# A change to a kernel

A Trainium2 kernel in Tile. Each change is traced through the code before it is run; then its result is given, and at the end why.

## The inputs

From the reference program:

~~~python
D_MODEL = 2048
BATCH = 1
SEQ = 512
DEPTH = 1
CHUNK = 64
D_RWKV = D_MODEL // 2
D_HGRN = D_MODEL - D_RWKV
RWKV_HEAD = 64
RWKV_HEADS = D_RWKV // RWKV_HEAD
DECAY_RANK = max(32, int(round(1.8 * D_RWKV ** 0.5 / 32)) * 32)
A_RANK = max(32, int(round(1.8 * D_RWKV ** 0.5 / 32)) * 32)
VRES_RANK = max(32, int(round(1.3 * D_RWKV ** 0.5 / 32)) * 32)
HGRN_EXPAND = 128
HGRN_HEADS = D_HGRN // HGRN_EXPAND
HGRN_HEAD_V = D_HGRN // HGRN_HEADS
RWKV_COLS = 4 * D_RWKV + DECAY_RANK + A_RANK
HGRN_COLS = 4 * D_HGRN
IN_COLS = RWKV_COLS + HGRN_COLS
ALPHA = (2 * DEPTH) ** 0.25
BETA = (8 * DEPTH) ** -0.25
LN_EPS = 1e-5
GN_EPS = 64e-5
RMS_EPS = 1e-5
LB_FLOOR = 1e-30
kernel_name = "rwkv7_hgrn2_parallel_deepnorm"
~~~

The reference program's inputs, by name, type and shape:

~~~text
x: float32 [1, 512, 2048]
w_in: float32 [1, 2048, 8320]
shift_mu: float32 [1, 4224]
w_decay0: float32 [1, 1024]
w_decay_up: float32 [1, 64, 1024]
a0: float32 [1, 1024]
a_up: float32 [1, 64, 1024]
k_k: float32 [1, 1024]
k_a: float32 [1, 1024]
r_k: float32 [1, 1024]
ln_x_w: float32 [1, 1024]
ln_x_b: float32 [1, 1024]
v_mix0: float32 [0, 1024]
v_mix_down: float32 [0, 1024, 32]
v_mix_up: float32 [0, 32, 1024]
lb_logits: float32 [1, 1024]
g_norm_w: float32 [1, 1024]
w_out: float32 [1, 2048, 2048]
ln_w: float32 [1, 2048]
ln_b: float32 [1, 2048]
~~~

## The kernel

This version passes the check below.

~~~python
import math
import concourse.bass as bass
import concourse.tile as tile
from concourse import mybir
from concourse._compat import with_exitstack
F32 = mybir.dt.float32
F32R = mybir.dt.float32r
U8 = mybir.dt.uint8
AF = mybir.ActivationFunctionType
ALU = mybir.AluOpType
AX = mybir.AxisListType
PSUM = bass.MemoryType.PSUM
P = 128
T = 512
D = 2048
KT = D // P
DR = 1024
NPAIR = 8
NHEAD = 8
C = 64
NCH = T // C
LEVELS = (1, 2, 4, 8, 16, 32, 64)
DECAY = math.exp(-0.5)
ALPHA = 2.0 ** 0.25
LN_EPS = 1e-5
GN_EPS = 64e-5
RMS_EPS = 1e-5
HALF = 1024
PC_MU, PC_W0, PC_A0, PC_KK, PC_KA, PC_RK, PC_GW, PC_GB, PC_LB, PC_HW, NPC = (
    0, 33, 41, 49, 57, 65, 73, 81, 89, 97, 105)
def _order():
    o = [("w", 0)]
    for g in range(NPAIR // 2):
        for p in (2 * g, 2 * g + 1):
            o += [("k", p), ("r", p), ("v", p)]
            if g:
                o.append(("z", p - 2))
        o += [("q", 2 * g), ("f", 2 * g), ("g", 2 * g), ("i", g)]
        o += [("q", 2 * g + 1), ("f", 2 * g + 1), ("g", 2 * g + 1)]
    return o + [("z", NPAIR - 2), ("z", NPAIR - 1)]
SETS = {AF.Sigmoid: ("sigmoid",), AF.Tanh: ("exp", "sigmoid"), AF.Exp: ("exp",)}
class Plan:
    AFTER = {"pe": 0.2, "act": 0.145, "dve": 0.13, "pool": 0.06, "dma": 0.0, None: 0.1}
    TO_PE = 0.12
    LEAD = 0.05
    SLACK = 0.6
    EARLY = 0.1
    def __init__(self, room):
        self.clock = {"pe": 0.0, "dve": 0.0, "act": 0.0, "pool": 0.0, "dma": 0.0}
        self.table = None
        self.queues = []
        self.ready, self.busy = {}, {}
        self.room = room
        self.slots = {tag: [(0, 0.0)] * n for tag, n in room.items()}
        self.count, self.used = 0, {}
    def start(self, e, op):
        t = 0.0
        for r in op.reads:
            t = max(t, self.seen(r, e))
        for w in op.writes:
            x, by = self.busy.get(w, (0.0, e))
            if e != "pe" or by is None:
                t = max(t, x if by == e else x + self.AFTER[by])
        return t
    def seen(self, name, e):
        x, by = self.ready.get(name, (-1.0, None))
        if by == e == "pe":
            return x
        return x + self.AFTER[by] + (self.TO_PE if e == "pe" else 0.0)
    def best(self, op):
        c = []
        for e, cost, f in op.ways:
            if op.table and self.table not in op.table:
                cost += 1.3
            r = self.start(e, op)
            s = max(r, self.clock[e])
            c.append((s + cost, s, r, e, f))
        return min(c, key=lambda x: x[0])
    def issue(self, op, way=None):
        end, s, r, e, f = way or self.best(op)
        if e=="pe" and s>self.clock["pe"]+0.01:
            import sys
            self.lead=getattr(self,"lead",0)+s-self.clock["pe"]
        f()
        if op.table and self.table not in op.table:
            self.table = op.table[0]
        self.clock[e] = end
        self.count += 1
        for x in op.reads + op.writes:
            self.used[x] = self.count
        for w in op.writes:
            self.ready[w] = (end, e)
            self.busy[w] = (end, e)
        for x in op.reads:
            if self.busy.get(x, (0.0, e))[0] <= end:
                self.busy[x] = (end, e)
    def fetched(self, tile, size):
        self.clock["dma"] = max(self.clock["dma"], self.clock["pe"]) + size * 128 / 360e3
        self.ready[tile.tensor.name] = (self.clock["dma"] + 2.0, "dma")
    def queue(self):
        self.queues.append([])
        return self.queues[-1]
    def add(self, queue, gen):
        queue.append([gen, None, False])
    def free(self, tag, n=1):
        return len(self.slots[tag]) >= n
    def step(self, th):
        now = self.clock["pe"]
        gen, item, held = th
        if not held:
            item = next(gen, StopIteration)
            if item is StopIteration:
                th[0] = None
                return True
            th[1:] = item, True
        if callable(item):
            if not item():
                return False
        else:
            way = self.best(item)
            end, s, r, e, f = way
            if e == "pe":
                if r > now + self.LEAD:
                    return False
            elif s > now + self.SLACK or r > max(self.clock[e], now) + self.EARLY:
                return False
            self.issue(item, way)
        th[2] = False
        return True
    def pump(self):
        moved = False
        for q in self.queues:
            while q and self.step(q[0]):
                moved = True
                if q[0][0] is None:
                    q.pop(0)
        return moved
    def until(self, test):
        idle = 0
        while not test():
            if self.pump():
                idle = 0
            else:
                self.clock["pe"] += 0.05
                import sys
                f=sys._getframe(1)
                kk=(f.f_code.co_name,f.f_lineno)
                self.idle=getattr(self,"idle",{})
                self.idle[kk]=self.idle.get(kk,0)+0.05
                idle += 1
                if idle > 4000:
                    raise RuntimeError("no thread can go on")
    def run(self, gen):
        for item in gen:
            if callable(item):
                self.until(item)
            else:
                self.issue(item)
class Op:
    def __init__(self, ways, reads, writes, table=None):
        def key(ap):
            return getattr(ap, "tensor", ap).name
        self.ways, self.table = ways, table
        self.reads, self.writes = [key(a) for a in reads], [key(a) for a in writes]
@with_exitstack
def mixer_kernel(ctx, tc, x_t, x_r, w_all, par, up, ln_wb, consts, hmask, out):
    nc = tc.nc
    pe, sc_e, dve, pool = nc.tensor, nc.scalar, nc.vector, nc.gpsimd
    cpool = ctx.enter_context(tc.tile_pool(name="cpool", bufs=1))
    spool = ctx.enter_context(tc.tile_pool(name="spool", bufs=1))
    ppool = ctx.enter_context(tc.tile_pool(name="ppool", bufs=1, space=PSUM))
    dpool = ctx.enter_context(tc.tile_pool(name="dpool", bufs=1, space=bass.MemoryType.DRAM))
    ctx.enter_context(tc.manual_schedule())
    def LOG(*a):
        print(f"{plan.clock['pe']:7.1f}", *a, "   free", {k:len(plan.slots[k]) for k in ("t","q4","big","inv","g","mix","main","acc")})
    uid = [0]
    def nm(s):
        uid[0] += 1
        return f"{s}{uid[0]}"
    PBUFS = {"main": 4, "acc": 2, "mix": 2}
    BUFS = {"t": 16, "q4": 6, "big": 1, "inv": 2, "ia": 1, "g": 4, "wr": 2, "wh": 3, "wl": 3, "pf": 1,
            "pc": 4, "up": 1, "uph": 1, "mv": 4, "rs": 8, "scan": 2, "sm": 2, "ksq": 2, "tot": 2}
    plan = Plan({**BUFS, **PBUFS})
    tags = {}
    def st(tag, shape, dt=F32):
        return spool.tile(shape, dt, tag=tag, name=nm(tag), bufs=BUFS[tag])
    def take(tag, shape=(P, T), dt=F32):
        if not plan.free(tag):
            raise RuntimeError(f"no room: {tag}")
        slot = min(plan.slots[tag])
        plan.slots[tag].remove(slot)
        if tag in PBUFS:
            t = ppool.tile(list(shape), dt, tag=tag, name=nm(tag), bufs=PBUFS[tag])
        else:
            t = st(tag, list(shape), dt)
        name = t.tensor.name
        plan.busy[name] = (slot[1], None)
        tags[name] = tag
        return t
    def drop(*tiles):
        for t in tiles:
            name = t.tensor.name
            plan.slots[tags.pop(name)].append((plan.used.get(name, plan.count), plan.busy[name][0]))
    def room(**need):
        return lambda: all(plan.free(tag, n) for tag, n in need.items())
    def has(S, *names):
        return lambda: all(n in S for n in names)
    def landed(*tiles):
        names = [getattr(t, "tensor", t).name for t in tiles]
        def test():
            now = plan.clock["pe"] + plan.LEAD
            if not plan.free("mix") or min(plan.slots["mix"])[1] + 0.15 > now:
                return False
            return all(n in plan.ready and plan.seen(n, "pe") <= now for n in names)
        return test
    def size(ap):
        n = 1
        for s in ap.shape[1:]:
            n *= s
        return n
    def mm(o, l, r, start=True, stop=True, **kw):
        n = max(size(l), size(r), 32) / 600.0
        return Op([("pe", n / 4 if r.dtype == F32R else n,
                    lambda: pe.matmul(o, l, r, start=start, stop=stop, **kw))], [l, r], [o])
    def tr(o, i):
        return Op([("pe", 0.11, lambda: pe.transpose(o, i, ident))], [i], [o])
    def act_way(o, i, f, scale=1.0, bias=0.0):
        cost = 0.1 + size(o) * 0.00083
        if f == AF.Copy:
            return "act", cost, lambda: sc_e.activation(o, i, f, scale=scale)
        return "act", cost, lambda: sc_e.activation(o, i, f, scale=scale, bias=bias)
    def act(o, i, f, scale=1.0, bias=0.0):
        return Op([act_way(o, i, f, scale, bias)], [i], [o], SETS.get(f))
    def dve_op(reads, o, f, n=None, per=0.00105):
        return Op([("dve", 0.08 + (n or size(o)) * per, f)], reads, [o])
    def tt(o, a, b, f=ALU.mult):
        return dve_op([a, b], o, lambda: dve.tensor_tensor(o, a, b, f))
    def ts(o, a, s1, s2, f1, f2=None):
        if f2 is None:
            return dve_op([a], o, lambda: dve.tensor_scalar(o, a, s1, None, f1), per=0.0008)
        return dve_op([a], o, lambda: dve.tensor_scalar(o, a, s1, s2, f1, f2), per=0.0008)
    def stt(o, a, s, b, f1, f2):
        return dve_op([a, b], o, lambda: dve.scalar_tensor_tensor(o, a, s, b, f1, f2))
    def red(o, i):
        return dve_op([i], o, lambda: dve.tensor_reduce(o, i, AX.X, ALU.add), size(i))
    def cpred(o, m, i):
        return dve_op([i], o, lambda: dve.copy_predicated(o, m, i))
    def dtr(o, i):
        return dve_op([i], o, lambda: dve.transpose(o, i))
    def dve_tt_way(o, a, b, f=ALU.mult):
        return "dve", 0.08 + size(o) * 0.00105, lambda: dve.tensor_tensor(o, a, b, f)
    def pool_tt_way(o, a, b, f=ALU.mult):
        return "pool", 0.1 + size(o) * 0.0022, lambda: pool.tensor_tensor(o, a, b, f)
    def pool_tt(o, a, b, f):
        return Op([pool_tt_way(o, a, b, f)], [a, b], [o])
    def rsqrt(o, i):
        return Op([("pool", 0.2 + size(o) * 0.166,
                    lambda: pool.tensor_tensor(o, i, mhalf[:, : size(o)], ALU.pow))], [i], [o])
    def memset(o, v):
        return Op([("pool", 0.1, lambda: pool.memset(o, v))], [], [o])
    def copy(o, i, scale=1.0):
        if scale != 1.0:
            f = lambda: dve.tensor_scalar(o, i, scale, None, ALU.mult)
        else:
            f = lambda: dve.tensor_copy(o, i)
        return Op([act_way(o, i, AF.Copy, scale), ("dve", 0.08 + size(o) * 0.00105, f)], [i], [o])
    splits = plan.queue()
    evacs = plan.queue()
    def split(hi, lo, raw):
        yield act(hi, raw, AF.Copy)
        yield tt(lo, raw, hi.bitcast(F32), ALU.subtract)
    def wide(tag):
        return spool.tile([P, T], F32R, tag=tag, name=nm(tag), bufs=KT)
    xh, xl = [wide("xh") for _ in range(KT)], [wide("xl") for _ in range(KT)]
    raws, parts = {}, {}
    nload = w_all.shape[0]
    QT = HALF // 2
    def load(j):
        if j < nload:
            raws[j] = st("wr", [P, HALF])
            nc.sync.dma_start(raws[j], w_all[j])
            plan.fetched(raws[j], 4 * HALF)
    def ready(i, tags=("wh", "wl")):
        if i < 2 * nload and i not in parts:
            parts[i] = tuple(st(t, [P, QT], F32R) for t in tags)
            def run():
                yield from split(*parts[i], raws[i // 2][:, i % 2 * QT : i % 2 * QT + QT])
                if i % 2:
                    load(i // 2 + 2)
            plan.add(splits, run())
    def three(ps, lh, ll, rh, rl, first, last):
        n = size(rh)
        for i, (l, r) in enumerate(((lh, rh), (lh, rl), (ll, rh))):
            plan.clock["pe"] += n / 2370.0
            pe.matmul(ps, l, r, start=first and i == 0, stop=last and i == 2)
            plan.pump()
        if last:
            plan.ready[ps.tensor.name] = plan.busy[ps.tensor.name] = (plan.clock["pe"], "pe")
    def by_now(t):
        n = t.tensor.name
        return n in plan.ready and plan.seen(n, "pe") <= plan.clock["pe"] + plan.LEAD
    def part(i, width):
        ready(i)
        hi, lo = parts[i]
        plan.until(lambda: by_now(lo))
        return (hi.rearrange("p (k c) -> p k c", c=width), lo.rearrange("p (k c) -> p k c", c=width))
    def main_ps(tags=("main",)):
        def test():
            now = plan.clock["pe"]
            return [t for t in tags if plan.free(t) and min(plan.slots[t])[1] + 0.15 <= now]
        plan.until(test)
        return take(min(test(), key=lambda t: min(plan.slots[t])[1]))
    def proj(u, hook=None):
        ps = main_ps()
        for j in range(4):
            if hook:
                hook(j)
            hi, lo = part(4 * u + j, P)
            for kk in range(4):
                if kk == 1:
                    ready(4 * u + j + 1)
                if kk == 2:
                    ready(4 * u + j + 2)
                k = 4 * j + kk
                three(ps, hi[:, kk], lo[:, kk], xh[k], xl[k], k == 0, k == KT - 1)
        return ps
    def rows(q, width, lh, ll, fin, order=range(KT), hook=None, tags=("main",), early=None):
        pss = []
        per = QT // width
        for j in range(KT // per):
            if hook:
                hook(j)
            hi, lo = part(q + j, width)
            for t in range(4):
                if j == 0:
                    pss.append(main_ps(tags)[:, :width])
                if early:
                    for i in early[j][t - 1 : t]:
                        ready(q + i, ("t", "t") if i in IN_T else ("wh", "wl"))
                elif 0 < t < 3:
                    ready(q + j + t)
                sl = slice(t * P, t * P + P)
                for kk in range(per):
                    n = j * per + kk
                    k = order[n]
                    three(pss[t], lh[k][:, sl], ll[k][:, sl], hi[:, kk], lo[:, kk], n == 0, n == KT - 1)
                if j == KT // per - 1:
                    fin(t, pss[t])
    nunit = [0]
    def unit(n=1):
        u = nunit[0]
        nunit[0] += n
        return u
    cst = cpool.tile([P, 4 * P + T], F32, tag="cst", name="cst")
    ident = cst[:, 0:P]
    ones_blk = cst[:, P : 2 * P]
    ones_all = cst[:, 2 * P : 3 * P]
    mask_r = cst[:, 3 * P : 4 * P]
    reset = cst[:, 4 * P : 4 * P + T]
    ones_r = cpool.tile([P, P], F32R, tag="ones_r", name="ones_r")
    hm = cpool.tile([P, 64 * len(LEVELS)], U8, tag="hm", name="hm")
    pr = cpool.tile([P, NPC], F32, tag="pr", name="pr")
    om = cpool.tile([P, 33], F32, tag="om", name="om")
    half = cpool.tile([P, 8, 8], F32, tag="half", name="half")
    mhalf = cpool.tile([P, 8], F32, tag="mhalf", name="mhalf")
    lw = cpool.tile([P, 6, 8], F32, tag="lw", name="lw")
    olb, lbm = lw[:, 4], lw[:, 5]
    HW0, HA0, HKA, HRK, HGW, HGB, HHW, HOKA = range(8)
    def hcol(i, p):
        return half[:, i, p : p + 1]
    def pcol(base, p):
        return pr[:, base + p : base + p + 1]
    def constants():
        raw = st("ksq", [P, T])[:, : 64 * len(LEVELS)]
        for t, a in ((pr, par), (cst, consts), (raw, hmask)):
            nc.sync.dma_start(t, a)
            plan.fetched(t, 4 * size(t))
        yield ts(om, pr[:, PC_MU : PC_MU + 33], -1.0, 1.0, ALU.mult, ALU.add)
        for i, c in enumerate((PC_W0, PC_A0, PC_KA, PC_RK, PC_GW, PC_GB, PC_HW)):
            yield ts(half[:, i], pr[:, c : c + 8], 0.5, None, ALU.mult)
        yield ts(half[:, HOKA], half[:, HKA], -1.0, 1.0, ALU.mult, ALU.add)
        yield memset(mhalf, -0.5)
        yield dve_op([raw], hm, lambda: dve.tensor_copy(hm, raw))
        yield act(ones_r, ones_blk, AF.Copy)
    def lower_bounds():
        l = pr[:, PC_LB : PC_LB + 8]
        yield tt(lw[:, 0], l, l, ALU.max)
        yield tt(lw[:, 1], l, lw[:, 0], ALU.subtract)
        yield act(lw[:, 1], lw[:, 1], AF.Exp)
        yield dve_op([lw], lw, lambda: dve.reciprocal(lw[:, 2], lw[:, 1]), 8)
        yield tt(lw[:, 2], lw[:, 2], lw[:, 1])
        yield tt(lw[:, 3], lw[:, 2], lw[:, 2], ALU.subtract)
        yield ts(lw[:, 4], lw[:, 3], -1.0, 1.0, ALU.mult, ALU.add)
        yield ts(lw[:, 5], lw[:, 3], 1e-30, None, ALU.max)
    def chunks(t):
        return t.rearrange("p (c s) -> p c s", s=C)
    RESERVE = 4
    def evac_room(n=1):
        return lambda: plan.free("t", n + RESERVE)
    def shift(ps, col, put):
        def run():
            yield evac_room()
            t = take("t")
            yield act(t, ps, AF.Identity, scale=om[:, col : col + 1])
            yield stt(t[:, 1:], ps[:, : T - 1], pcol(PC_MU, col), t[:, 1:], ALU.mult, ALU.add)
            drop(ps)
            put(t)
        plan.add(evacs, run())
    gated = [None] * KT
    SPILL = (0, 1, 2, 3, 4, 5, 8, 9, 10, 11, 12, 13)
    spill = dpool.tile([len(SPILL), P, T], F32, tag="spill", name="spill")
    def put_gated(k, g):
        gated[k] = g
        if k in SPILL:
            nc.gpsimd.dma_start(spill[SPILL.index(k)], g)
            drop(g)
    scores = {}
    def rwkv_prep(S, p):
        yield room(t=3, q4=2, up=1, uph=1, pf=1, rs=1, ksq=1)
        upw = take("up", [P, 2, P])
        nc.sync.dma_start(upw, up[p])
        plan.fetched(upw, 8 * P)
        ar = take("q4", [P, NCH, 2 * C])
        bk = take("q4", [P, NCH, 2 * C])
        a, sg, kx2 = take("t"), take("t"), take("t")
        uph = take("uph", [P, 2, P], F32R)
        yield act(uph, upw, AF.Copy)
        for i, own in enumerate((slice(64, 128), slice(0, 64))):
            yield tt(uph[own, i], upw[own, i], uph[own, i].bitcast(F32), ALU.subtract)
        drop(upw)
        yield has(W, "wa")
        LOG("prep", p)
        for i, (o, xs, own, h) in enumerate(((sg, wah, slice(0, 64), HW0), (a, aah, slice(64, 128), HA0))):
            yield landed(uph, xs, wal)
            ps = take("mix")
            yield mm(ps, uph[:, i], xs, stop=False)
            yield mm(ps, uph[own, i], wal[own], start=False)
            yield act(o, ps, AF.Tanh, scale=0.5, bias=hcol(h, p))
            drop(ps)
        drop(uph)
        yield Op([act_way(sg, sg, AF.Identity, bias=1.0),
                  ("dve", 0.08 + T * 0.0008, lambda: dve.tensor_scalar(sg, sg, 1.0, None, ALU.add))], [sg], [sg])
        yield Op([("dve", 1.15, lambda: dve.tensor_tensor_scan(sg, reset, sg, 0.0, ALU.mult, ALU.add))],
                 [sg], [sg])
        pf = take("pf", [P, NCH, C + 1])
        yield memset(pf[:, :, 0:1], 1.0)
        yield has(S, "k")
        k = S["k"]
        yield act(kx2, k, AF.Identity, scale=pcol(PC_KK, p))
        yield landed(kx2)
        pss = take("mix")
        for j in range(4):
            yield tr(pss[:, j * P : j * P + P], kx2[:, j * P : j * P + P])
        sq = take("ksq")
        yield act(sq, pss, AF.Square)
        drop(pss)
        rs = take("rs", [P, 8])
        yield red(rs, sq.rearrange("p (i f) -> p i f", f=64))
        yield ts(rs, rs, 1e-24, None, ALU.max)
        yield rsqrt(rs, rs)
        rn = sq
        yield act(pf[:, :, 1:], chunks(sg), AF.Exp, scale=-DECAY / 2)
        yield act(sg, sg, AF.Exp, scale=DECAY / 2)
        pinv = sg
        S["pc"] = pc = take("pc", [P, NCH])
        yield copy(pc, pf[:, :, C])
        yield copy(rn.rearrange("p (i f) -> p i f", f=64), rs[:, :, None].to_broadcast([P, 8, 64]))
        yield landed(rn)
        psn = take("mix")
        for j in range(4):
            yield tr(psn[:, j * P : j * P + P], rn[:, j * P : j * P + P])
        kap = kx2
        yield tt(kap, kap, psn)
        drop(psn, rs, sq)
        yield tt(ar[:, :, :C], chunks(kap), pf[:, :, :C])
        yield stt(kap, a, 1.0, kap, ALU.add, ALU.mult)
        yield stt(bk[:, :, :C], chunks(kap), 0.5, chunks(pinv), ALU.mult, ALU.mult)
        yield ts(a, a, hcol(HKA, p), hcol(HOKA, p), ALU.mult, ALU.add)
        yield tt(k, k, a)
        yield tt(bk[:, :, C:], chunks(k), chunks(pinv))
        drop(a, kap, pinv)
        o = S["ot"] = take("t")
        S["o"] = o.rearrange("p (j f) -> p j f", f=P)
        yield has(S, "r")
        r = S["r"]
        yield tt(ar[:, :, C:], chunks(r), pf[:, :, 1:])
        drop(pf)
        yield stt(r, r, hcol(HRK, p), k, ALU.mult, ALU.mult)
        drop(k)
        S["ar"], S["bk"] = ar, bk
        odd = p % 2
        if odd == 0:
            yield room(big=1)
            scores[p // 2] = take("big", [P, 32, P])
        sc = scores[p // 2]
        for c4 in range(0, NCH, 4):
            pss = []
            for h in range(2):
                hs = slice(h * 64, h * 64 + 64)
                yield landed(bk, ar)
                ps = take("mix")
                pss.append(ps)
                for c in range(c4, c4 + 4):
                    yield mm(ps[:, (c - c4) * P : (c - c4 + 1) * P], bk[hs, c], ar[hs, c])
            for h in range(2):
                i0 = odd * 16 + h * NCH + c4
                yield tt(sc[:, i0 : i0 + 4], pss[h].rearrange("p (i f) -> p i f", f=P),
                         mask_r[:, None, :].to_broadcast([P, 4, P]))
                drop(pss[h])
        S["scored"] = True
        LOG("scored", p)
        yield has(S, "v")
        yield room(ksq=2)
        rh, rl = (take("ksq", [P, T], F32R) for _ in range(2))
        yield from split(rh, rl, r)
        yield landed(rh, rl, S["v"])
        psb = take("mix")
        yield mm(psb, ones_r, rh, stop=False)
        yield mm(psb, ones_r, rl, start=False)
        drop(rh, rl)
        yield tt(r, psb, S["v"])
        drop(psb)
        S["bv"] = r
        LOG("prepdone",p)
    def rwkv_invert(sc):
        yield room(inv=2)
        a_i = take("inv", [64, 32, 32])
        tmp = take("inv", [64, HALF])
        for q in range(2):
            qs = slice(32 * q, 32 * q + 32)
            yield dtr(a_i[qs], sc[qs, :, qs].rearrange("p i t -> p t i"))
        yield memset(a_i.rearrange("p t s -> p (t s)")[:, ::33], 1.0)
        for i in range(1, 31):
            n = 31 - i
            w = tmp[:, : n * i].rearrange("p (t c) -> p t c", c=i)
            yield tt(w, a_i[:, i + 1 :, i, None].to_broadcast([64, n, i]),
                     a_i[:, i, None, :i].to_broadcast([64, n, i]))
            yield tt(a_i[:, i + 1 :, :i], a_i[:, i + 1 :, :i], w, ALU.add)
        t11 = tmp[0:32].rearrange("p (s i) -> p s i", i=32)
        yield dtr(t11, a_i[0:32].rearrange("p t s -> p s t"))
        for q in (1, 0):
            qs = slice(32 * q, 32 * q + 32)
            yield dtr(sc[qs, :, qs].rearrange("p i t -> p t i"), a_i[qs])
        drop(a_i)
        yt = tmp[32:64].rearrange("p (i f) -> p i f", f=32)
        for i0 in (0, 16):
            yield landed(sc, tmp)
            pt = take("mix")
            py = pt.rearrange("p (i f) -> p i f", f=32)
            for i in range(i0, i0 + 16):
                yield mm(py[32:64, i - i0], sc[0:32, i, 32:64], t11[:, :, i])
            yield copy(yt[:, i0 : i0 + 16], py[32:64])
            drop(pt)
        for i0 in (0, 16):
            yield landed(sc, tmp)
            pt = take("mix")
            px = pt.rearrange("p (i f) -> p i f", f=32)
            for i in range(i0, i0 + 16):
                yield mm(px[0:32, i - i0], yt[:, i], sc[32:64, i, 32:64])
            yield copy(sc[0:32, i0 : i0 + 16, 32:64], px[0:32])
            drop(pt)
        drop(tmp)
    hc = [slice(64 * h, 64 * h + 64) for h in range(2)]
    def rwkv_scan(S, half, sc):
        yield has(S, "v")
        yield room(scan=1)
        pc, ar, bk, v = S["pc"], S["ar"], S["bk"], S["v"]
        o_all = S["o"]
        own = take("scan", [P, 8, P])
        zs, bts, bds, rt = [own[:, i] for i in range(3)], [own[:, 3], own[:, 4]], [own[:, 5], own[:, 6]], own[0:64, 7]
        zt = {}
        def turn(c):
            if c % 2 == 0:
                yield landed(v)
                pv = take("mix")
                yield tr(pv[:, :P], v[:, c * C : (c + 2) * C])
                for j in range(2):
                    zt[c + j] = zs[(c + j) % 3]
                    yield copy(zt[c + j][64:128], pv[64 * j : 64 * j + 64, :P])
                drop(pv)
            yield landed(bk)
            pb = take("mix")
            yield tr(pb[:, :P], bk[:, c])
            yield copy(bts[c % 2], pb[:, :P])
            drop(pb)
        yield from turn(0)
        bd = None
        for c in range(NCH):
            inst = [half * 16 + h * NCH + c for h in range(2)]
            z, bt = zt[c], bts[c % 2]
            yield lambda: plan.free("acc")
            px = take("acc")
            if c > 0:
                yield mm(px[:, :P], ar[:, c], bd)
            for h in range(2):
                yield mm(px[0:64, hc[h]], sc[64:128, inst[h], 0:64], z[64:128, hc[h]],
                         start=(c == 0), skip_group_check=True)
            yield copy(rt, px[0:64, :P], scale=-1.0)
            if c < NCH - 1:
                bn = bds[c % 2]
                if c == 0:
                    yield memset(bds[0], 0.0)
                    yield memset(bds[1], 0.0)
                else:
                    yield act(bn, bd, AF.Copy, scale=pc[:, c : c + 1])
                yield from turn(c + 1)
            yield landed(rt)
            psa = take("mix")
            for h in range(2):
                yield mm(psa[0:64, hc[h]], sc[0:64, inst[h], 0:64], rt[:, hc[h]])
            yield copy(z[0:64], psa[0:64, :P])
            drop(psa)
            if c < NCH - 1:
                yield landed(z, bt)
                pd = take("mix")
                yield mm(pd[:, :P], bt, z)
            for h in range(2):
                yield mm(px[64:128, hc[h]], sc[:, inst[h], 64:128], z[:, hc[h]],
                         start=(c == 0), skip_group_check=True)
            if c < NCH - 1:
                for h in range(2):
                    yield stt(bn[hc[h], hc[h]], pd[hc[h], hc[h]], pc[hc[h], c : c + 1],
                              bn[hc[h], hc[h]], ALU.mult, ALU.add)
                drop(pd)
                bd = bn
            yield copy(o_all[64 * (c % 2) : 64 * (c % 2) + 64, c // 2], px[64:128, :P])
            drop(px)
        drop(ar, bk, own, pc, v)
    def rwkv_finish(S, p):
        o_all = S["o"]
        yield room(sm=1, ksq=1)
        og = o_all.rearrange("p j (h i) -> p (j h) i", i=64)
        sm = take("sm", [P, 3, 8])
        sq = take("ksq", [P, 8, 64])
        yield red(sm[:, 0], og)
        yield ts(sm[:, 0], sm[:, 0], 1.0 / 64, None, ALU.mult)
        yield tt(og, og, sm[:, 0, :, None].to_broadcast([P, 8, 64]), ALU.subtract)
        yield act(sq, og, AF.Square)
        yield red(sm[:, 1], sq)
        yield ts(sm[:, 1], sm[:, 1], 1.0 / 64, GN_EPS, ALU.mult, ALU.add)
        yield rsqrt(sm[:, 2], sm[:, 1])
        yield tt(og, og, sm[:, 2, :, None].to_broadcast([P, 8, 64]))
        drop(sm, sq)
        yield has(S, "z", "bv")
        yield room(g=1, ksq=1)
        g = take("g")
        sz = take("ksq")
        z = S["z"]
        yield landed(o_all)
        po = take("mix")
        for j in range(4):
            yield tr(po[:, j * P : j * P + P], o_all[:, j])
        yield act(sz, z, AF.Tanh, scale=0.5)
        yield stt(g, po, hcol(HGW, p), S["bv"], ALU.mult, ALU.add)
        drop(po)
        yield stt(z, sz, 1.0, z, ALU.add, ALU.mult)
        yield stt(g, g, hcol(HGB, p), z, ALU.add, ALU.mult)
        drop(z, S["bv"], S["ot"], sz)
        put_gated(p, g)
        LOG("finish", p)
    def rwkv_group(SS, grp):
        yield lambda: all("scored" in S for S in SS)
        sc = scores[grp]
        LOG("invert", grp)
        yield from rwkv_invert(sc)
        LOG("scan",grp)
        done = []
        def run(S, half):
            yield from rwkv_scan(S, half, sc)
            done.append(half)
            LOG("scanned", grp, half)
            if len(done) == 2:
                drop(sc)
            plan.add(finishes, rwkv_finish(S, 2 * grp + half))
        for half in range(2):
            plan.add(scans[half], run(SS[half], half))
    def tiles(t):
        return t.rearrange("p (c t) -> p c t", t=P)
    def hgrn_head(S, h):
        yield has(S, "f", "q")
        yield room(t=1, q4=2, tot=2)
        q, f, k = S["q"], S["f"], S["k"]
        LOG("headstart", h)
        dt_ = take("t")
        dg = tiles(dt_)
        of = take("q4", [P, 6, P])
        qq = take("q4", [P, 4, 192])
        tots = [take("tot", [P, 256]) for _ in range(2)]
        yield copy(qq[:, :, :P], tiles(q))
        yield tt(q, q, f)
        yield copy(qq[:, :, P:], q.rearrange("p (c j two) -> p c j two", c=4, two=2)[:, :, :, 1])
        for c2 in range(2):
            yield landed(k, qq)
            pt = take("mix")
            ps = pt[:, :384].rearrange("p (c t) -> p c t", t=192)
            for c in range(2):
                cc = 2 * c2 + c
                yield mm(ps[:, c], k[:, cc * P : cc * P + P], qq[:, cc])
            d2 = dg[:, 2 * c2 : 2 * c2 + 2]
            yield tt(d2, ps[:, :, :P], ident[:, None, :].to_broadcast([P, 2, P]))
            yield cpred(d2.rearrange("p c (j two) -> p c j two", two=2)[:, :, :, 1],
                        hm[:, None, 0:64].to_broadcast([P, 2, 64]), ps[:, :, P:])
            drop(pt)
        drop(qq)
        tot = f
        for m, w in enumerate((2, 4, 8, 16, 32, 64, 128, 256)):
            hw = w // 2
            nb = T // w
            qv = q.rearrange("p (b two w) -> p b two w", two=2, w=hw)
            kv = k.rearrange("p (b two w) -> p b two w", two=2, w=hw)
            tv = tot[:, : T // hw].rearrange("p (b two) -> p b two", two=2)
            yield tt(qv[:, :, 1], qv[:, :, 1], tv[:, :, 0:1].to_broadcast([P, nb, hw]))
            yield tt(kv[:, :, 0], kv[:, :, 0], tv[:, :, 1:2].to_broadcast([P, nb, hw]))
            if w < 256:
                nt = tots[m % 2]
                yield tt(nt[:, :nb], tv[:, :, 0], tv[:, :, 1])
                tot = nt
            yield landed(q, k)
            ps = take("mix")
            if w <= 64:
                n = P - w
                for c in range(4):
                    yield mm(ps[:n, c * 64 : c * 64 + 64], k[:, c * P : c * P + n],
                             q[:, c * P : c * P + P].rearrange("p (b two w) -> p b two w", two=2, w=w)[:, :, 1])
                yield cpred(
                    dg.rearrange("p c (b two w) -> p c b two w", two=2, w=w)[:n, :, :, 1],
                    hm[:n, (m + 1) * 64 : (m + 2) * 64].rearrange("p (b w) -> p b w", w=w)[
                        :, None].to_broadcast([n, 4, 64 // w, w]),
                    ps[:n, :256].rearrange("p (c b w) -> p c b w", c=4, w=w))
            elif w == 128:
                for j in range(2):
                    yield mm(ps[:, j * P : j * P + P], k[:, 2 * j * P : 2 * j * P + P],
                             q[:, (2 * j + 1) * P : (2 * j + 2) * P])
                yield copy(of[:, 0:6:5], ps[:, : 2 * P].rearrange("p (j t) -> p j t", t=P))
            else:
                for j in range(2):
                    yield mm(ps[:, j * 256 : j * 256 + 256], k[:, j * P : j * P + P], q[:, 256:512])
                yield copy(of[:, 1:5], tiles(ps))
            drop(ps)
        drop(k, f, *tots)
        yield has(S, "i")
        yield room(g=1, rs=1)
        i_all = S["i"]
        hs = slice(h % 2 * P, h % 2 * P + P)
        yield landed(i_all, of, dg)
        po = take("mix")
        off = {(0, 1): 0, (0, 2): 1, (0, 3): 2, (1, 2): 3, (1, 3): 4, (2, 3): 5}
        for t in range(4):
            for s in range(t + 1):
                yield mm(po[:, t * P : t * P + P], dg[:, t] if s == t else of[:, off[(s, t)]],
                         i_all[:, s, hs], start=(s == 0), stop=(s == t))
        o2, g = q, take("g")
        yield act(o2, po, AF.Square)
        rs = take("rs", [P, 8])[:, :4]
        yield red(rs, tiles(o2))
        yield ts(rs, rs, 1.0 / P, 4.0 * RMS_EPS, ALU.mult, ALU.add)
        yield rsqrt(rs, rs)
        yield tt(tiles(o2), tiles(po), rs[:, :, None].to_broadcast([P, 4, P]))
        drop(po, of, dt_, rs)
        S["used"]()
        yield landed(o2)
        pn = take("mix")
        for j in range(4):
            yield tr(pn[:, j * P : j * P + P], o2[:, j * P : j * P + P])
        yield has(S, "g")
        yield stt(g, pn, hcol(HHW, h), S["g"], ALU.mult, ALU.mult)
        drop(S["g"], pn, o2)
        put_gated(8 + h, g)
        LOG("head", h)
    def silu2(ps, put):
        def run():
            yield evac_room()
            t = take("t")
            yield act(t, ps, AF.Tanh, scale=0.5)
            yield stt(t, t, 1.0, ps, ALU.add, ALU.mult)
            drop(ps)
            put(t)
        plan.add(evacs, run())
    def gates(ps, h, put):
        def run():
            yield evac_room(2)
            f, k = take("t"), take("t")
            yield act(f, ps, AF.Sigmoid)
            yield act(k, ps, AF.Sigmoid, scale=-1.0)
            drop(ps)
            yield ts(f, f, olb[:, h : h + 1], lbm[:, h : h + 1], ALU.mult, ALU.add)
            yield ts(k, k, olb[:, h : h + 1], None, ALU.mult)
            put(f, k)
        plan.add(evacs, run())
    scans = [plan.queue(), plan.queue()]
    groups, finishes, preps = plan.queue(), plan.queue(), plan.queue()
    heads = plan.queue()
    u0, u1 = unit(), unit()
    zero = take("q4", [P, T])
    pool.memset(zero, 0.0)
    warm = take("mix")
    for _ in range(3):
        pe.matmul(warm, zero[:, :P], zero)
    plan.clock["pe"] = 5.0
    plan.busy[warm.tensor.name] = (5.0, "pe")
    drop(zero, warm)
    def first(q, tag):
        if q >= 4:
            raw = take("g")
        elif q % 2 == 0:
            raws[q // 2] = st("wr", [P, HALF])
            raw = raws[q // 2][:, :QT]
        else:
            raw = raws[q // 2][:, QT:]
        nc.sync.dma_start(raw, w_all[q // 2, :, q % 2 * QT : q % 2 * QT + QT])
        plan.fetched(raw, 4 * QT)
        def run():
            parts[q] = tuple(st(t, [P, QT], F32R) for t in ((tag, tag) if tag else ("wh", "wl")))
            yield from split(*parts[q], raw)
            if q >= 4:
                drop(raw)
            elif q % 2:
                load(2 * u1 + 2 + q // 2)
        return run
    def token(k):
        raw = take("t")
        nc.sync.dma_start(raw, x_t[:, k])
        plan.fetched(raw, 4 * T)
        def run():
            yield from split(xh[k], xl[k], raw)
            drop(raw)
        return run
    plan.clock["dma"] = 0.7
    arrive = []
    def fetch(k):
        if k % 4 == 0:
            w0, w1 = first(4 * u0 + k // 4, None), first(4 * u1 + k // 4, "q4")
        x = token(k)
        arrive.append([w0, x, w1] if k % 4 == 0 else [x])
    for k in range(12):
        fetch(k)
    ps0, ps1 = main_ps(), main_ps()
    queued = 0
    for k in range(KT):
        while queued < min(k + 5, KT):
            for run in arrive[queued]:
                plan.add(splits, run())
            queued += 1
        if 2 <= k < 6:
            plan.until(room(t=1))
            fetch(k + 10)
        if k == 6:
            plan.add(evacs, constants())
        if k >= 13:
            ready(4 * u1 + k - 9)
        qs = (4 * u0 + k // 4, 4 * u1 + k // 4)
        plan.until(lambda: by_now(xl[k]) and all(q in parts and by_now(parts[q][1]) for q in qs))
        for ps, q in zip((ps0, ps1), qs):
            hi, lo = (a.rearrange("p (k c) -> p k c", c=P) for a in parts[q])
            three(ps, hi[:, k % 4], lo[:, k % 4], xh[k], xl[k], k == 0, k == KT - 1)
    wah, aah, wal = (cpool.tile([P, T], F32R, tag=n, name=n) for n in ("wah", "aah", "wal"))
    W = {}
    def put_wa(t):
        def run():
            f = take("t")
            lo, hi = slice(0, 64), slice(64, 128)
            yield act(f[lo], t[lo], AF.Tanh)
            yield act(f[hi], t[lo], AF.Tanh)
            yield act(wah, f, AF.Copy)
            yield tt(wal[lo], f[lo], wah[lo].bitcast(F32), ALU.subtract)
            yield copy(t[lo], t[hi])
            yield act(aah, t, AF.Copy)
            yield tt(wal[hi], t[hi], aah[hi].bitcast(F32), ALU.subtract)
            drop(t, f)
            W["wa"] = True
            yield from lower_bounds()
        plan.add(evacs, run())
    shift(ps0, 32, put_wa)
    gh, gl = [None] * KT, [None] * KT
    korder = list(range(6)) + list(range(8, 14)) + [14, 6, 15, 7]
    asked, whole = [], []
    def reload(n):
        while len(asked) < min(n, KT):
            k = korder[len(asked)]
            asked.append(k)
            if k in SPILL:
                plan.until(lambda: gated[k] is not None and plan.free("t", 1))
                gated[k] = take("t")
                nc.sync.dma_start(gated[k], spill[SPILL.index(k)])
                plan.fetched(gated[k], 4 * T)
    def split_gated(n):
        while len(whole) < min(n, KT):
            k = korder[len(whole)]
            reload(len(whole) + 5)
            plan.until(lambda: gated[k] is not None)
            gh[k], gl[k] = wide("xh"), wide("xl")
            plan.run(split(gh[k], gl[k], gated[k]))
            drop(gated[k])
            whole.append(k)
    def begin_out(j):
        reload(4)
        if j:
            split_gated(j)
    col0 = {"r": 0, "k": 8, "v": 16, "z": 24}
    SS = [{} for p in range(NPAIR)]
    HS = [{} for _ in range(NHEAD)]
    for name, j in _order()[1:]:
        if name == "i":
            ia = []
            def used(ia=ia):
                ia.append(None)
                if len(ia) == 3:
                    drop(ia[0])
            def fin(t, ps, ia=ia, j=j, used=used):
                def run():
                    if t == 0:
                        yield room(ia=1)
                        ia.append(take("ia", [P, 4, 2 * P]))
                    yield copy(ia[0][:, t], ps)
                    drop(ps)
                    if t == 3:
                        for S in HS[2 * j : 2 * j + 2]:
                            S.update(i=ia[0], used=used)
                plan.add(evacs, run())
            rows(4 * unit(2), 2 * P, xh, xl, fin)
            continue
        if name == "k":
            plan.add(preps, rwkv_prep(SS[j], j))
            if j % 2 == 1:
                plan.add(groups, rwkv_group(SS[j - 1 : j + 1], j // 2))
        if name == "q":
            plan.add(heads, hgrn_head(HS[j], j))
        LOG("          proj",name,j)
        if (name, j) == ("k", 0):
            ps = ps1
        else:
            ps = proj(unit(), begin_out if (name, j) == ("z", NPAIR - 1) else None)
        if name in col0:
            shift(ps, col0[name] + j, lambda t, S=SS[j], n=name: S.__setitem__(n, t))
        elif name == "f":
            gates(ps, j, lambda f, k, S=HS[j]: S.update(f=f, k=k))
        else:
            silu2(ps, lambda t, S=HS[j], n=name: S.__setitem__(n, t))
    earlies, norms = plan.queue(), plan.queue()
    stats = cpool.tile([P, 4, 5, 6], F32, tag="stats", name="stats")
    ys = [[None] * 4 for _ in range(4)]
    yt = []
    lnw = []
    POOL_COLS = (768, 768, 768, 576)
    blocks = [(0, 512), (512, 512), (1024, 512), (1536, 256), (1792, 256)]
    def row_out(t, b, ps, xr, last=True):
        c0, n = blocks[b]
        d, o = c0 // T, c0 % T
        if o == 0:
            ys[t][d] = yt[4 * t + d]
        y = ys[t][d][:, o : o + n]
        def run():
            yield stt(y, xr[:, o : o + n], ALPHA, ps, ALU.mult, ALU.add)
            drop(ps)
            if last:
                drop(xr)
        def rest():
            yield Op([("dve", 0.07 + n * 0.00105, lambda: dve.bn_stats(stats[:, t, b], y))], [y], [stats])
            c = max(c0, POOL_COLS[t])
            if c < c0 + n:
                yw, w = ys[t][d][:, c - d * T : o + n], lnw[0][:, 0, c : c0 + n]
                yield Op([dve_tt_way(yw, yw, w), pool_tt_way(yw, yw, w)], [yw, w], [yw])
        plan.add(evacs, run())
        plan.add(norms, rest())
    def residual(t, c0, n):
        xr = take("g")
        nc.sync.dma_start(xr, x_r[t, :, c0 : c0 + n])
        plan.fetched(xr, 4 * n)
        return xr
    xrs = {}
    def fin(t, ps, b):
        c0, n = blocks[b]
        if b == 0 and t == 0:
            for i in range(8):
                y2 = take("q4" if i < 6 else "inv", [P, 2, T])
                yt.extend((y2[:, 0], y2[:, 1]))
        row_out(t, b, ps, xrs[t], n == T)
    def ahead(j, b):
        if b == 0:
            split_gated(j + 2)
            if j == 8:
                plan.until(room(big=1))
                lnw.append(take("big", [P, 2, D]))
                nc.sync.dma_start(lnw[0], ln_wb[None].to_broadcast([P, 2, D]))
                plan.fetched(lnw[0], 8 * D)
        c0, n = blocks[b]
        t = j - (KT // 2 if n == T else 0) - 3
        if 0 <= t < 4:
            plan.until(room(g=1))
            xrs[t] = residual(t, c0, T)
    IN_T = (3, 4, 8, 9, 10, 11, 12, 13)
    early = ((2, 3, 4), (5,), (6,), (7, 8), (9, 10), (11, 12), (13, 14), (15,))
    for b in range(4):
        w = blocks[b][1]
        rows(4 * unit(w // P), w, gh, gl, lambda t, ps, b=b: fin(t, ps, b), korder, lambda j, b=b: ahead(j, b),
             ("main", "acc", "mix") if b else ("main",), early if b == 3 else None)
    last = 4 * unit(2)
    for t in range(4):
        sl = slice(t * P, t * P + P)
        ps = main_ps(("main", "acc", "mix"))[:, :256]
        for n, k in enumerate(korder):
            hi, lo = part(last + n // 2, 256)
            three(ps, gh[k][:, sl], gl[k][:, sl], hi[:, n % 2], lo[:, n % 2], n == 0, n == KT - 1)
        row_out(t, 4, ps, xrs[t])
        def finish(t=t):
            mv, rs = take("mv", [P, 4]), take("rs", [P, 1])
            yield Op([("dve", 0.1, lambda: dve.bn_aggr(mv[:, 0:2], stats[:, t]))], [stats], [mv])
            yield ts(mv[:, 1:2], mv[:, 1:2], LN_EPS, None, ALU.add)
            yield rsqrt(rs, mv[:, 1:2])
            yield ts(mv[:, 2:3], mv[:, 0:1], -1.0, None, ALU.mult)
            def columns(c0, c1):
                y = ys[t][c0 // T][:, c0 % T : (c1 - 1) % T + 1]
                return y, lnw[0][:, 0, c0:c1], lnw[0][:, 1, c0:c1], out[t * P : t * P + P, c0:c1]
            def early():
                yield ts(mv[:, 3:4], mv[:, 2:3], rs, None, ALU.mult)
                for c0, c1 in ((0, T), (T, POOL_COLS[t])):
                    y, w, b, o = columns(c0, c1)
                    yield act(y, y, AF.Identity, scale=rs, bias=mv[:, 3:4])
                    yield pool_tt(y, y, w, ALU.mult)
                    yield pool_tt(y, y, b, ALU.add)
                    nc.sync.dma_start(o, y)
            plan.add(earlies, early())
            for c0, c1 in ((POOL_COLS[t], 2 * T), (2 * T, 3 * T), (3 * T, 4 * T)):
                y, w, b, o = columns(c0, c1)
                yield stt(y, w, mv[:, 2:3], y, ALU.mult, ALU.add)
                yield stt(y, y, rs, b, ALU.mult, ALU.add)
                nc.scalar.dma_start(o, y)
        plan.add(norms, finish())
    plan.until(lambda: not any(plan.queues))
    for k_ in sorted(plan.idle,key=lambda k:-plan.idle[k]): print("IDLE",k_,round(plan.idle[k_],1))
    print("CLOCK",plan.clock)
def _layout(inputs):
    import numpy as np
    f = {k: np.asarray(v) for k, v in inputs.items()}
    x = f["x"][0]
    x_t = np.ascontiguousarray(x.T.reshape(KT, P, T).transpose(1, 0, 2))
    x_r = np.ascontiguousarray(x.reshape(4, P, D))
    w, wo = f["w_in"][0], f["w_out"][0]
    hg = 4 * DR + P
    units = []
    def cols(m, c0, n, per):
        a = m[:, c0 : c0 + n].reshape(KT // per, per, P, n).transpose(0, 2, 1, 3)
        units.append(a.reshape(KT // per, P, per * n))
    first = {"w": 4 * DR, "r": 0, "k": DR, "v": 2 * DR, "z": 3 * DR,
             "q": hg, "f": hg + DR, "i": hg + 2 * DR, "g": hg + 3 * DR}
    for name, j in _order():
        n = 2 * P if name == "i" else P
        cols(w, first[name] + j * n, n, HALF // n)
    k_order = list(range(6)) + list(range(8, 14)) + [14, 6, 15, 7]
    wo = wo.reshape(KT, P, D)[k_order].reshape(D, D)
    for d in range(3):
        cols(wo, d * T, T, 2)
    for d in (1536, 1792):
        cols(wo, d, 256, 4)
    w_all = np.concatenate(units, 0)
    def ch(a):
        return a.reshape(-1, P).T
    par = np.concatenate(
        [ch(f["shift_mu"][0])]
        + [ch(f[n][0]) for n in ("w_decay0", "a0", "k_k", "k_a", "r_k", "ln_x_w", "ln_x_b",
                                 "lb_logits", "g_norm_w")], 1)
    wu, au = (f[n][0].reshape(64, NPAIR, P).transpose(1, 0, 2) for n in ("w_decay_up", "a_up"))
    up = np.stack([np.concatenate([a, a], 1) for a in (wu, au)], 2)
    ln_wb = np.stack([f["ln_w"][0], f["ln_b"][0]], 0)
    e = np.arange(P)
    ident = np.eye(P, dtype=np.float32)
    blk = e[:, None] // 64 == e[None, :] // 64
    s, t = e[:, None] % 64, e[None, :] % 64
    strict = (s < t).astype(np.float32)
    m = np.where(e[None, :] < 64, np.where(e[:, None] < 64, -strict, strict), (s <= t))
    reset = np.tile(np.arange(T) % C != 0, (P, 1))
    consts = np.concatenate([ident, blk, np.ones((P, P)), m, reset], 1).astype(np.float32)
    hm = []
    for b in LEVELS:
        odd = e.reshape(-1, 2, b)[:, 1].reshape(-1)
        hm.append((e[:, None] // b == odd[None, :] // b - 1).astype(np.float32))
    hm = np.concatenate(hm, 1)
    arrs = dict(x_t=x_t, x_r=x_r, w_all=w_all, par=par, up=up, ln_wb=ln_wb, consts=consts, hmask=hm)
    return {k: np.ascontiguousarray(v) for k, v in arrs.items()}
def kernel(**inputs):
    import numpy as np
    import concourse.bacc as bacc
    from concourse.bass_utils import run_bass_kernel_spmd
    arrays = _layout(inputs)
    nc = bacc.Bacc("TRN2", target_bir_lowering=False, num_devices=1)
    args = [
        nc.dram_tensor(n, a.shape, mybir.dt.from_np(a.dtype), kind="ExternalInput").ap()
        for n, a in arrays.items()
    ]
    out = nc.dram_tensor("out", (T, D), F32, kind="ExternalOutput").ap()
    with tile.TileContext(nc) as tc:
        mixer_kernel(tc, *args, out)
    r = run_bass_kernel_spmd(nc, [arrays], core_ids=[0])
    return np.asarray(r.results[0]["out"]).reshape(1, T, D)
~~~

## The check

Each version is built for the chip and then run in the instruction-level simulator with its race detector on. The run must end, and the outputs must be finite and agree with the reference within bounds. A version can fail by a data race, a semaphore race, a deadlock, NaN or inf, wrong values, a read of memory that it has not written, or a refusal by the build. The simulator fills memory that was never written with NaN and refuses most reads of bytes that still belong to an earlier tile. Tile gives a tile its slot at its first write; tiles of one tag take their slots in the order in which the code first writes them, while other ready work may be reordered; a deadlock over slots is found when the kernel is built.

## Change 1, to the kernel above

~~~diff
--- before.py
+++ after.py
@@ -936,13 +936,39 @@
             gates(ps, j, lambda f, k, S=HS[j]: S.update(f=f, k=k))
         else:
             silu2(ps, lambda t, S=HS[j], n=name: S.__setitem__(n, t))
-    earlies, norms = plan.queue(), plan.queue()
+    sums, earlies, norms = plan.queue(), plan.queue(), plan.queue()
     stats = cpool.tile([P, 4, 5, 6], F32, tag="stats", name="stats")
     ys = [[None] * 4 for _ in range(4)]
     yt = []
     lnw = []
     POOL_COLS = (768, 768, 768, 576)
     blocks = [(0, 512), (512, 512), (1024, 512), (1536, 256), (1792, 256)]
+    def finish(t):
+        mv, rs = take("mv", [P, 4]), take("rs", [P, 1])
+        yield Op([("dve", 0.1, lambda: dve.bn_aggr(mv[:, 0:2], stats[:, t]))], [stats], [mv])
+        yield ts(mv[:, 1:2], mv[:, 1:2], LN_EPS, None, ALU.add)
+        yield ts(mv[:, 2:3], mv[:, 0:1], -1.0, None, ALU.mult)
+        yield rsqrt(rs, mv[:, 1:2])
+        def columns(c0, c1):
+            y = ys[t][c0 // T][:, c0 % T : (c1 - 1) % T + 1]
+            return y, lnw[0][:, 0, c0:c1], lnw[0][:, 1, c0:c1], out[t * P : t * P + P, c0:c1]
+        def early():
+            yield pool_tt(mv[:, 3:4], mv[:, 2:3], rs, ALU.mult)
+            for c0, c1 in ((0, T), (T, POOL_COLS[t])):
+                y, w, b, o = columns(c0, c1)
+                yield act(y, y, AF.Identity, scale=rs, bias=mv[:, 3:4])
+                yield pool_tt(y, y, w, ALU.mult)
+                yield pool_tt(y, y, b, ALU.add)
+                nc.sync.dma_start(o, y)
+        def late():
+            cols = [columns(*c) for c in ((POOL_COLS[t], 2 * T), (2 * T, 3 * T), (3 * T, 4 * T))]
+            for y, w, b, o in cols:
+                yield stt(y, w, mv[:, 2:3], y, ALU.mult, ALU.add)
+            for y, w, b, o in cols:
+                yield stt(y, y, rs, b, ALU.mult, ALU.add)
+                nc.scalar.dma_start(o, y)
+        plan.add(earlies, early())
+        plan.add(norms, late())
     def row_out(t, b, ps, xr, last=True):
         c0, n = blocks[b]
         d, o = c0 // T, c0 % T
@@ -954,6 +980,9 @@
             drop(ps)
             if last:
                 drop(xr)
+            plan.add(sums, rest())
+            if b == 4:
+                plan.add(sums, finish(t))
         def rest():
             yield Op([("dve", 0.07 + n * 0.00105, lambda: dve.bn_stats(stats[:, t, b], y))], [y], [stats])
             c = max(c0, POOL_COLS[t])
@@ -961,7 +990,6 @@
                 yw, w = ys[t][d][:, c - d * T : o + n], lnw[0][:, 0, c : c0 + n]
                 yield Op([dve_tt_way(yw, yw, w), pool_tt_way(yw, yw, w)], [yw, w], [yw])
         plan.add(evacs, run())
-        plan.add(norms, rest())
     def residual(t, c0, n):
         xr = take("g")
         nc.sync.dma_start(xr, x_r[t, :, c0 : c0 + n])
@@ -1002,30 +1030,6 @@
             hi, lo = part(last + n // 2, 256)
             three(ps, gh[k][:, sl], gl[k][:, sl], hi[:, n % 2], lo[:, n % 2], n == 0, n == KT - 1)
         row_out(t, 4, ps, xrs[t])
-        def finish(t=t):
-            mv, rs = take("mv", [P, 4]), take("rs", [P, 1])
-            yield Op([("dve", 0.1, lambda: dve.bn_aggr(mv[:, 0:2], stats[:, t]))], [stats], [mv])
-            yield ts(mv[:, 1:2], mv[:, 1:2], LN_EPS, None, ALU.add)
-            yield rsqrt(rs, mv[:, 1:2])
-            yield ts(mv[:, 2:3], mv[:, 0:1], -1.0, None, ALU.mult)
-            def columns(c0, c1):
-                y = ys[t][c0 // T][:, c0 % T : (c1 - 1) % T + 1]
-                return y, lnw[0][:, 0, c0:c1], lnw[0][:, 1, c0:c1], out[t * P : t * P + P, c0:c1]
-            def early():
-                yield ts(mv[:, 3:4], mv[:, 2:3], rs, None, ALU.mult)
-                for c0, c1 in ((0, T), (T, POOL_COLS[t])):
-                    y, w, b, o = columns(c0, c1)
-                    yield act(y, y, AF.Identity, scale=rs, bias=mv[:, 3:4])
-                    yield pool_tt(y, y, w, ALU.mult)
-                    yield pool_tt(y, y, b, ALU.add)
-                    nc.sync.dma_start(o, y)
-            plan.add(earlies, early())
-            for c0, c1 in ((POOL_COLS[t], 2 * T), (2 * T, 3 * T), (3 * T, 4 * T)):
-                y, w, b, o = columns(c0, c1)
-                yield stt(y, w, mv[:, 2:3], y, ALU.mult, ALU.add)
-                yield stt(y, y, rs, b, ALU.mult, ALU.add)
-                nc.scalar.dma_start(o, y)
-        plan.add(norms, finish())
     plan.until(lambda: not any(plan.queues))
     for k_ in sorted(plan.idle,key=lambda k:-plan.idle[k]): print("IDLE",k_,round(plan.idle[k_],1))
     print("CLOCK",plan.clock)
~~~

### Trace

1. The diff, hunk by hunk.
   - Queue line: a third queue, `sums`, is created ahead of `earlies` and `norms`.
   - `finish(t)` becomes a function of the kernel body. It touches tags `mv` and `rs`, `stats[:, t]`, the `ys` tiles, `lnw[0]` and `out`. `mv[:, 3:4]` is now made by `pool_tt` rather than `ts`. The column tail moves to `late()`, with three first passes, then three second passes with stores.
   - `row_out`: `run()` ends with `plan.add(sums, rest())`, and for `b == 4` also `plan.add(sums, finish(t))`.
   - `row_out`: the old `plan.add(norms, rest())` goes.
   - The final loop loses its local `finish` and `plan.add(norms, finish())`.
   - No tile shape, tag or PSUM bank changes.

2. Names and closures. `run` refers to `rest`, which is defined after it in `row_out`. `run()` is a generator, created by `plan.add(evacs, run())` after `def rest`, so the name is bound. `finish` is bound before any `row_out` call. Its `t` is a parameter, so no loop variable is captured late. `earlies` and `norms` exist before it is stepped. The parameter `last` of `row_out` stays separate from the outer `last = 4 * unit(2)`.

3. Can the queue machinery lose the new entries? `pump` goes over `self.queues` with `while q and self.step(q[0])`. Code after the last `yield` of `run` executes inside `next(gen, StopIteration)` and appends to `sums`, another list. `finish` is stepped from `sums` and appends to `earlies` and `norms`. The popped head is in each case the generator that ended. The final `plan.until(lambda: not any(plan.queues))` tests every list; while an evacuation is unfinished, `evacs` is non-empty, so the test cannot succeed before `sums` gets its entry. Closed.

4. Is each bn_stats emitted after the write of its y? For t=0, b=0: `run` yields `stt(y, xr[...], ALPHA, ps, ...)` into `ys[0][0][:, 0:512]`. Only after that op is issued does the generator resume, drop `ps` and add `rest()`. The read `dve.bn_stats(stats[:, 0, 0], y)` therefore follows in program order, and the framework draws the RAW edge. Previously the two sat in separate queues with only the planner's clock between them, so the new order is stricter.

5. Does the aggregate see five written groups? `evacs` is FIFO. Rows b=0..3 call `fin` for t=0..3 each, then the last loop calls `row_out(t, 4, ...)`. So `sums` receives (0,0),(1,0),(2,0),(3,0), then the b=1 set, and so on, ending with rest(0,4), finish(0), rest(1,4), finish(1), up to finish(3). For t=0, groups 0..4 of `stats[:, 0]` were all emitted before `bn_aggr`. For t=3 likewise. No unwritten group is read.

6. Is the weight multiply before `late()`? In `rest` for b=1, t=0: c = max(512, 768) = 768, so columns 768..1023 are multiplied by `lnw[0][:, 0, ...]` after their statistics. For t=3, c = 576. Blocks 2, 3 and 4 are multiplied whole. These are `sums` entries ahead of `finish(t)`, and `late()` is added only after the four yields of `finish`. So every y in `late` already holds y·w when its first pass is emitted.

7. Arithmetic of `late`. First pass: w·(-mean) + y·w. Second: that times rs, plus b. Doing all three first passes before the second ones touches disjoint ranges: (768,1024), (1024,1536), (1536,2048). For t=0, `columns(768, 1024)` gives `ys[0][1][:, 256:512]`; (1024,1536) gives 0 : 1535 % 512 + 1 = 512. For t=3 the first range is 64:512 of tile 1. Each `nc.scalar.dma_start(o, y)` follows resumption after its own second pass. Values match the previous order.

8. `early` against `late` on one tile. `early` writes columns 0..511 and 512..767 (575 for t=3) and stores them from the sync queue; `late` starts at 768 (576). No byte is shared. Together they cover 0..2047 once. The unscaled y in `early` is correct, since `rest` left columns below POOL_COLS alone; (y·rs − mean·rs)·w + b follows.

9. The engine move of `mv[:, 3:4]`. Operands are SBUF fp32 `[P, 1]` slices: `mv[:, 2:3]` from VectorE and `rs` from the GpSimd pow. No PSUM operand appears, so the Trainium skill's ban on GpSimd touching PSUM is not met. The GPSIMD page warns that a Pool instruction reading partitions another core wrote is unordered; here input and output partitions coincide, core k keeping its own 16. The activation's bias read of `mv[:, 3:4]` and scale read of `rs` are cross-engine edges the framework orders. Neighbours on Pool are `rsqrt` before and the y multiplies after, both through tracked tiles. The write of `mv[:, 3:4]` and VectorE's scalar read of `mv[:, 2:3]` touch different bytes.

10. Slots. `take("mv")` runs four times against 4 buffers and nothing else uses the tag. `take("rs")` runs four times against 8. Earlier users drop theirs in `rwkv_prep` and `hgrn_head`; the projected outputs have been finished by the time `split_gated` waits for every `gated[k]`, so all 8 are free. `finish` is stepped only after b=4 evacuations, so neither `take` can raise. `yt` is taken in `fin` at b=0, t=0, before any changed code has run. `lnw` is taken at j=8 of block 0, ahead of the b=1 `rest`.

11. Could a wait cycle form? Under manual scheduling each engine keeps emission order, and each dependency points to an earlier emitted instruction: `late` after `rest`, stores after second passes. PSUM `ps` is dropped in `run` after its only reader, as before, and `sums` holds no PSUM. The `xr` drop comes after the stt too. If VectorE is behind, `until` advances the clock by 0.05 up to 4000 idle steps, far beyond these backlogs.

12. Weighing. The new queue ties statistics to evacuation, the aggregate to all five groups, and the tail to the weight multiply. The riskiest new access is the first pass in `late()` reading y that must already carry w. It is closed by `plan.add(sums, finish(t))` following `plan.add(sums, rest())` in one FIFO queue. The Pool product is legal and tracked. No fault was found; the forecast is that the version passes.

Verdict before the run: it passes the check (chance of passing: 95 in 100).

### Result

The version passed the check.

## Why change 1 passed

A near version read memory that it had not written, or went out of bounds:

~~~text
RuntimeError: Attempt to read data for sbuf tensor inv1643_9381 (id: 1110) accessed memory that's potentially conflicting with
  - inv1274_7318 (line 186, id: 859)
~~~

From that version to this one (the hunks that bear on the fault; one other is left out):

~~~diff
--- before.py
+++ after.py
@@ -955,4 +981,7 @@
             if last:
                 drop(xr)
+            plan.add(sums, rest())
+            if b == 4:
+                plan.add(sums, finish(t))
         def rest():
             yield Op([("dve", 0.07 + n * 0.00105, lambda: dve.bn_stats(stats[:, t, b], y))], [y], [stats])
@@ -962,5 +991,4 @@
                 yield Op([dve_tt_way(yw, yw, w), pool_tt_way(yw, yw, w)], [yw, w], [yw])
         plan.add(evacs, run())
-        plan.add(sums, rest())
     def residual(t, c0, n):
         xr = take("g")
@@ -1003,31 +1031,4 @@
             three(ps, gh[k][:, sl], gl[k][:, sl], hi[:, n % 2], lo[:, n % 2], n == 0, n == KT - 1)
         row_out(t, 4, ps, xrs[t])
-        def finish(t=t):
-            mv, rs = take("mv", [P, 4]), take("rs", [P, 1])
-            yield Op([("dve", 0.1, lambda: dve.bn_aggr(mv[:, 0:2], stats[:, t]))], [stats], [mv])
-            yield ts(mv[:, 1:2], mv[:, 1:2], LN_EPS, None, ALU.add)
-            yield ts(mv[:, 2:3], mv[:, 0:1], -1.0, None, ALU.mult)
-            yield rsqrt(rs, mv[:, 1:2])
-            def columns(c0, c1):
-                y = ys[t][c0 // T][:, c0 % T : (c1 - 1) % T + 1]
-                return y, lnw[0][:, 0, c0:c1], lnw[0][:, 1, c0:c1], out[t * P : t * P + P, c0:c1]
-            def early():
-                yield pool_tt(mv[:, 3:4], mv[:, 2:3], rs, ALU.mult)
-                for c0, c1 in ((0, T), (T, POOL_COLS[t])):
-                    y, w, b, o = columns(c0, c1)
-                    yield act(y, y, AF.Identity, scale=rs, bias=mv[:, 3:4])
-                    yield pool_tt(y, y, w, ALU.mult)
-                    yield pool_tt(y, y, b, ALU.add)
-                    nc.sync.dma_start(o, y)
-            def late():
-                cols = [columns(*c) for c in ((POOL_COLS[t], 2 * T), (2 * T, 3 * T), (3 * T, 4 * T))]
-                for y, w, b, o in cols:
-                    yield stt(y, w, mv[:, 2:3], y, ALU.mult, ALU.add)
-                for y, w, b, o in cols:
-                    yield stt(y, y, rs, b, ALU.mult, ALU.add)
-                    nc.scalar.dma_start(o, y)
-            plan.add(earlies, early())
-            plan.add(norms, late())
-        plan.add(sums, finish())
     plan.until(lambda: not any(plan.queues))
     for k_ in sorted(plan.idle,key=lambda k:-plan.idle[k]): print("IDLE",k_,round(plan.idle[k_],1))
~~~

The weakest place is `dve.bn_stats(stats[:, t, b], y)` being emitted before the `stt` that writes `y`. The planner does not prevent this: `start` looks up `ready` by tile name. A tile never written gives -1.0, and one whose other columns were written gives an old time. `step` can hold the `stt` because `ps` is fresh while letting `bn_stats` go. `plan.add(sums, rest())`, now run after the `stt` has been issued, closes it; `plan.add(sums, finish(t))` follows it in the same queue.

The near version called `plan.add(sums, rest())` beside `plan.add(evacs, run())`. Its message reports a read of an `inv` tile whose bytes still belong to an earlier `inv` tile. Only t=3 uses `inv` for `ys`. Up to the first `finish` its emission matches that of the kernel that passed, so the likely read is t=3, b=4: columns 256 to 511 of `ys[3][3]`, whose lower half b=3 had written. The original kernel had the same split, but there `norms` also carried the six `stt` of `finish(2)` ahead of that `rest`, which likely delayed it enough.

The rule, from the checker text and the message, is that a read emitted before its write can find memory that was never written or another tile's bytes.

The trace in hindsight. The forecast was right. Step 4 decided it: the generator resumes and adds `rest()` only after the `stt` is issued. It also saw that before "the two sat in separate queues with only the planner's clock between them", which is the near version's fault. Step 12 ranked the first pass in `late()` as riskiest, whereas the near run points to the `bn_stats` read; step 4 had already closed that. The result settles the slot and queue doubts of steps 3, 10 and 11 for this build. Step 11's "far beyond these backlogs" was an estimate, not a count. Chip behaviour is not run.

To carry over. When a hand-written planner moves readers to another queue, check that the reader cannot be emitted before its writer has been issued, by enqueuing it only then, by FIFO order in one queue or by a test such as `has(S, ...)`; a readiness time kept per tile name does not cover unwritten tiles or unwritten columns.
